# Modulation columns by PE transpose and vector reduce, head loops unrolled, startup loads reordered and late loads moved to the GpSimd queue

A Trainium2 kernel in raw Bass, reviewed for correctness before it was run.

## The reference

~~~python
import math
import jax
import jax.numpy as jnp
from jax import lax
import numpy as np
D_MODEL = 1024
BATCH = 1
SEQ = 128
DEPTH = 2
DEC_BATCH = 1
DEC_SEQ = 256
PAST_LEN = 128
GRID_W = 64
N_MIXERS = 2
N_HGRN_LAYERS = (DEPTH + 1) // 2
N_ATTN_LAYERS = DEPTH // 2
HGRN_HEADS = D_MODEL // 128
HGRN_DK = D_MODEL // HGRN_HEADS
HGRN_DV = D_MODEL // HGRN_HEADS
HGRN_CHUNK = 32
DIFF_HEADS = 8
DIFF_QK_DIM = D_MODEL // (2 * DIFF_HEADS)
DIFF_V_DIM = D_MODEL // DIFF_HEADS
ROPE_THETA = 10000.0
Q_BLOCK = 128
MOE_GROUPS = 4
MOE_EXPERTS_PER_GROUP = 4
MOE_N_EXPERTS = MOE_GROUPS * MOE_EXPERTS_PER_GROUP
MOE_TOP_K = 2
MOE_D_FF = D_MODEL // 2
EPS = 1e-6
kernel_name = "hybrid_hgrn2_diffattn_hmoe_diffusion_step"
def rmsnorm(x, g):
    xf = x.astype(jnp.float32)
    y = xf * lax.rsqrt(jnp.mean(xf * xf, axis=-1, keepdims=True) + EPS)
    return (y * g.astype(jnp.float32)).astype(x.dtype)
def modulation(cvec, w_ada, b_ada):
    m = jax.nn.silu(cvec) @ w_ada + b_ada
    return jnp.split(m, 6, axis=-1)
def hgrn2_chunk_scan(q, k, v, logf, s0):
    T = q.shape[-2]
    n = T // HGRN_CHUNK
    def chunks(a):
        a = a.reshape(a.shape[:-2] + (n, HGRN_CHUNK, a.shape[-1]))
        return jnp.moveaxis(a, -3, 0)
    causal = jnp.tril(jnp.ones((HGRN_CHUNK, HGRN_CHUNK), dtype=bool))[:, :, None]
    def step(S, inp):
        qc, kc, vc, gc = inp
        b = jnp.cumsum(gc, axis=-2)
        rel = b[..., :, None, :] - b[..., None, :, :]
        dec = jnp.exp(jnp.where(causal, rel, -jnp.inf))
        att = jnp.einsum('...td,...sd,...tsd->...ts', qc, kc, dec)
        o = att @ vc + jnp.einsum('...td,...dv->...tv', qc * jnp.exp(b), S)
        b_last = b[..., -1:, :]
        S_new = (jnp.exp(b_last[..., 0, :])[..., None] * S
                 + jnp.einsum('...sd,...sv->...dv', kc * jnp.exp(b_last - b), vc))
        return S_new, o
    s_fin, o = lax.scan(step, s0, (chunks(q), chunks(k), chunks(v), chunks(logf)))
    o = jnp.moveaxis(o, 0, -3)
    return o.reshape(o.shape[:-3] + (T, o.shape[-1])), s_fin
def hgrn2_mixer(u, w_in, lb, onorm_g, w_out, s0):
    Bn, T, _ = u.shape
    q, inp, zf, zb, g = jnp.split(u @ w_in, 5, axis=-1)
    def heads(a):
        return a.reshape(Bn, T, HGRN_HEADS, -1).transpose(0, 2, 1, 3).astype(jnp.float32)
    def bidir(a_f, a_b):
        return jnp.stack([heads(a_f), jnp.flip(heads(a_b), axis=2)], axis=1)
    z = bidir(zf, zb)
    lbd = lb.astype(jnp.float32).reshape(2, HGRN_HEADS, 1, HGRN_DK)
    logf = jnp.log(lbd + (1.0 - lbd) * jax.nn.sigmoid(z))
    k = (1.0 - lbd) * jax.nn.sigmoid(-z)
    o, s_fin = hgrn2_chunk_scan(bidir(q, q), k, bidir(inp, inp), logf, s0.astype(jnp.float32))
    o = o[:, 0] + jnp.flip(o[:, 1], axis=2)
    o = o.transpose(0, 2, 1, 3).astype(u.dtype)
    o = rmsnorm(o, onorm_g) * jax.nn.silu(g.reshape(Bn, T, HGRN_HEADS, HGRN_DV))
    return o.reshape(Bn, T, D_MODEL) @ w_out, s_fin.astype(u.dtype)
def diff_attn_qkv(u, w_qkv, qn_g, kn_g):
    Bn, T, _ = u.shape
    q, k, v = jnp.split(u @ w_qkv, 3, axis=-1)
    q = rmsnorm(q.reshape(Bn, T, DIFF_HEADS, 2, DIFF_QK_DIM), qn_g)
    k = rmsnorm(k.reshape(Bn, T, DIFF_HEADS, 2, DIFF_QK_DIM), kn_g)
    v = v.reshape(Bn, T, DIFF_HEADS, DIFF_V_DIM)
    return q, k, v
def diff_lambda(lam_p, layer_idx):
    lf = lam_p.astype(jnp.float32)
    lam_init = 0.8 - 0.6 * math.exp(-0.3 * layer_idx)
    lam = jnp.exp(jnp.sum(lf[0] * lf[1])) - jnp.exp(jnp.sum(lf[2] * lf[3])) + lam_init
    return lam, lam_init
def diff_attention(q, k, v, lam):
    Bn, Tq = q.shape[0], q.shape[1]
    nb = Tq // Q_BLOCK
    qb = jnp.moveaxis(q.reshape(Bn, nb, Q_BLOCK, DIFF_HEADS, 2, DIFF_QK_DIM), 1, 0)
    scale = DIFF_QK_DIM ** -0.5
    def block(qi):
        s = jnp.einsum('bqhcd,bkhcd->bhcqk', qi, k).astype(jnp.float32) * scale
        p = jax.nn.softmax(s, axis=-1)
        a = (p[:, :, 0] - lam * p[:, :, 1]).astype(v.dtype)
        return jnp.einsum('bhqk,bkhv->bqhv', a, v)
    o = lax.map(block, qb)
    return jnp.moveaxis(o, 0, 1).reshape(Bn, Tq, DIFF_HEADS, DIFF_V_DIM)
def diff_attn_out(o, subln_g, lam_init, w_out):
    Bn, T = o.shape[0], o.shape[1]
    o = rmsnorm(o, subln_g) * (1.0 - lam_init)
    return o.reshape(Bn, T, D_MODEL) @ w_out
def rope_1d(x, ang):
    x1, x2 = jnp.split(x, 2, axis=-1)
    c = jnp.cos(ang).astype(x.dtype)
    s = jnp.sin(ang).astype(x.dtype)
    return jnp.concatenate([x1 * c - x2 * s, x2 * c + x1 * s], axis=-1)
def axial_rope(x, ang_row, ang_col):
    xr, xc = jnp.split(x, 2, axis=-1)
    return jnp.concatenate([rope_1d(xr, ang_row), rope_1d(xc, ang_col)], axis=-1)
def hier_moe(u, w_group, b_group, w_expert, b_expert, w_gate, w_up, w_down):
    shp = u.shape
    xt = u.reshape(-1, D_MODEL)
    g_prob = jax.nn.softmax((xt @ w_group + b_group).astype(jnp.float32), axis=-1)
    g_w, g_idx = lax.top_k(g_prob, 1)
    e_logits = (xt @ w_expert + b_expert).astype(jnp.float32).reshape(-1, MOE_GROUPS, MOE_EXPERTS_PER_GROUP)
    e_sel = jnp.take_along_axis(e_logits, g_idx[:, :, None], axis=1)[:, 0]
    e_w, e_idx = lax.top_k(jax.nn.softmax(e_sel, axis=-1), MOE_TOP_K)
    e_w = e_w / jnp.sum(e_w, axis=-1, keepdims=True)
    expert_id = g_idx * MOE_EXPERTS_PER_GROUP + e_idx
    combine = jnp.sum(jax.nn.one_hot(expert_id, MOE_N_EXPERTS, dtype=jnp.float32)
                      * (g_w * e_w)[..., None], axis=1)
    h = jax.nn.silu(jnp.einsum('nd,edf->nef', xt, w_gate)) * jnp.einsum('nd,edf->nef', xt, w_up)
    h = h * combine.astype(h.dtype)[:, :, None]
    y = jnp.einsum('nef,efd->nd', h, w_down)
    return y.reshape(shp)
def setup_inputs(seed: int = 0) -> dict:
    key = jax.random.key(seed)
    ks = jax.random.split(key, 32)
    f32 = jnp.float32
    D = D_MODEL
    def nrm(k, shape, scale):
        return jax.random.normal(k, shape, f32) * scale
    return {
        "x_prompt": nrm(ks[0], (BATCH, SEQ, D), 1.0),
        "x_sample": nrm(ks[1], (DEC_BATCH, DEC_SEQ, D), 1.0),
        "c": nrm(ks[2], (DEC_BATCH, D), 1.0),
        "cache_k": nrm(ks[3], (DEC_BATCH, N_ATTN_LAYERS, PAST_LEN, DIFF_HEADS, 2, DIFF_QK_DIM), 1.0),
        "cache_v": nrm(ks[4], (DEC_BATCH, N_ATTN_LAYERS, PAST_LEN, DIFF_HEADS, DIFF_V_DIM), 1.0),
        "state_hgrn": nrm(ks[5], (DEC_BATCH, N_HGRN_LAYERS, 2, HGRN_HEADS, HGRN_DK, HGRN_DV), 0.5),
        "c_ctx": nrm(ks[6], (D,), 1.0),
        "norm_g": 1.0 + nrm(ks[7], (DEPTH, 2, D), 0.01),
        "w_ada": nrm(ks[8], (DEPTH, D, 6 * D), 0.5 * D ** -0.5),
        "b_ada": nrm(ks[9], (DEPTH, 6 * D), 0.01),
        "hgrn_w_in": nrm(ks[10], (N_HGRN_LAYERS, D, 5 * D), D ** -0.5),
        "hgrn_lb_logits": nrm(ks[11], (N_HGRN_LAYERS, 2, D), 0.5),
        "hgrn_onorm_g": 1.0 + nrm(ks[12], (N_HGRN_LAYERS, HGRN_DV), 0.01),
        "hgrn_w_out": nrm(ks[13], (N_HGRN_LAYERS, D, D), D ** -0.5),
        "attn_w_qkv": nrm(ks[14], (N_ATTN_LAYERS, D, 3 * D), D ** -0.5),
        "attn_qn_g": 1.0 + nrm(ks[15], (N_ATTN_LAYERS, DIFF_QK_DIM), 0.01),
        "attn_kn_g": 1.0 + nrm(ks[16], (N_ATTN_LAYERS, DIFF_QK_DIM), 0.01),
        "attn_lambda": nrm(ks[17], (N_ATTN_LAYERS, 4, DIFF_QK_DIM), 0.1),
        "attn_subln_g": 1.0 + nrm(ks[18], (N_ATTN_LAYERS, DIFF_V_DIM), 0.01),
        "attn_w_out": nrm(ks[19], (N_ATTN_LAYERS, D, D), D ** -0.5),
        "moe_w_group": nrm(ks[20], (DEPTH, D, MOE_GROUPS), D ** -0.5),
        "moe_b_group": nrm(ks[21], (DEPTH, MOE_GROUPS), 0.01),
        "moe_w_expert": nrm(ks[22], (DEPTH, D, MOE_N_EXPERTS), D ** -0.5),
        "moe_b_expert": nrm(ks[23], (DEPTH, MOE_N_EXPERTS), 0.01),
        "moe_w_gate": nrm(ks[24], (DEPTH, MOE_N_EXPERTS, D, MOE_D_FF), D ** -0.5),
        "moe_w_up": nrm(ks[25], (DEPTH, MOE_N_EXPERTS, D, MOE_D_FF), D ** -0.5),
        "moe_w_down": nrm(ks[26], (DEPTH, MOE_N_EXPERTS, MOE_D_FF, D), MOE_D_FF ** -0.5),
    }
def reference(x_prompt, x_sample, c, cache_k, cache_v, state_hgrn, c_ctx,
              norm_g, w_ada, b_ada,
              hgrn_w_in, hgrn_lb_logits, hgrn_onorm_g, hgrn_w_out,
              attn_w_qkv, attn_qn_g, attn_kn_g, attn_lambda, attn_subln_g, attn_w_out,
              moe_w_group, moe_b_group, moe_w_expert, moe_b_expert,
              moe_w_gate, moe_w_up, moe_w_down):
    Bp = x_prompt.shape[0]
    t_lat = x_sample.shape[1]
    rows = t_lat // GRID_W
    row = jnp.repeat(jnp.arange(rows), GRID_W).astype(jnp.float32)
    col = jnp.tile(jnp.arange(GRID_W), rows).astype(jnp.float32)
    half = DIFF_QK_DIM // 2
    inv_freq = ROPE_THETA ** (-jnp.arange(0, half, 2, dtype=jnp.float32) / half)
    ang_row = (row[:, None] * inv_freq).reshape(t_lat, 1, 1, -1)
    ang_col = (col[:, None] * inv_freq).reshape(t_lat, 1, 1, -1)
    lbs = jnp.cumsum(jax.nn.softmax(hgrn_lb_logits.astype(jnp.float32), axis=0), axis=0)
    lbs = lbs - lbs[0:1]
    xp, xs = x_prompt, x_sample
    new_k, new_v, new_s = [], [], []
    for i in range(DEPTH):
        j = i // N_MIXERS
        sh1p, sc1p, g1p, sh2p, sc2p, g2p = modulation(c_ctx, w_ada[i], b_ada[i])
        sh1s, sc1s, g1s, sh2s, sc2s, g2s = [m[:, None, :] for m in modulation(c, w_ada[i], b_ada[i])]
        hp = rmsnorm(xp, norm_g[i, 0]) * (1.0 + sc1p) + sh1p
        hs = rmsnorm(xs, norm_g[i, 0]) * (1.0 + sc1s) + sh1s
        if i % N_MIXERS == 0:
            s0 = jnp.zeros((Bp, 2, HGRN_HEADS, HGRN_DK, HGRN_DV), jnp.float32)
            yp, sp = hgrn2_mixer(hp, hgrn_w_in[j], lbs[j], hgrn_onorm_g[j], hgrn_w_out[j], s0)
            ys, _ = hgrn2_mixer(hs, hgrn_w_in[j], lbs[j], hgrn_onorm_g[j], hgrn_w_out[j], state_hgrn[:, j])
            new_s.append(sp)
        else:
            lam, lam_init = diff_lambda(attn_lambda[j], i)
            qp, kp, vp = diff_attn_qkv(hp, attn_w_qkv[j], attn_qn_g[j], attn_kn_g[j])
            yp = diff_attn_out(diff_attention(qp, kp, vp, lam), attn_subln_g[j], lam_init, attn_w_out[j])
            qs, ks_, vs = diff_attn_qkv(hs, attn_w_qkv[j], attn_qn_g[j], attn_kn_g[j])
            qs = axial_rope(qs, ang_row, ang_col)
            ks_ = axial_rope(ks_, ang_row, ang_col)
            k_all = jnp.concatenate([ks_, cache_k[:, j]], axis=1)
            v_all = jnp.concatenate([vs, cache_v[:, j]], axis=1)
            ys = diff_attn_out(diff_attention(qs, k_all, v_all, lam), attn_subln_g[j], lam_init, attn_w_out[j])
            new_k.append(kp)
            new_v.append(vp)
        xp = xp + g1p * yp
        xs = xs + g1s * ys
        hp = rmsnorm(xp, norm_g[i, 1]) * (1.0 + sc2p) + sh2p
        hs = rmsnorm(xs, norm_g[i, 1]) * (1.0 + sc2s) + sh2s
        xp = xp + g2p * hier_moe(hp, moe_w_group[i], moe_b_group[i], moe_w_expert[i], moe_b_expert[i],
                                 moe_w_gate[i], moe_w_up[i], moe_w_down[i])
        xs = xs + g2s * hier_moe(hs, moe_w_group[i], moe_b_group[i], moe_w_expert[i], moe_b_expert[i],
                                 moe_w_gate[i], moe_w_up[i], moe_w_down[i])
    return (xp, xs, jnp.stack(new_k, axis=1), jnp.stack(new_v, axis=1), jnp.stack(new_s, axis=1))
_drawn_inputs = setup_inputs
def setup_inputs(seed=0):
    import zlib
    import numpy as np
    out = dict(_drawn_inputs(seed))
    spreads = {}
    factors = {'state_hgrn': 4.336,
     'norm_g': 4.727,
     'b_ada': 2.819,
     'hgrn_onorm_g': 6.607,
     'attn_qn_g': 8.0,
     'attn_kn_g': 4.727,
     'attn_lambda': 5.179,
     'attn_subln_g': 7.648,
     'moe_b_group': 8.0,
     'moe_b_expert': 7.821}
    for name, (base, spread) in spreads.items():
        noise = np.random.default_rng([zlib.crc32(name.encode()), seed]).standard_normal(out[name].shape)
        drawn = base * np.exp(spread * noise) if base else spread * noise
        out[name] = jnp.asarray(drawn.astype(out[name].dtype))
    for name, factor in factors.items():
        out[name] = (out[name] * factor).astype(out[name].dtype)
    return out
~~~

## The kernel before

This version passed the check below.

Parts that the change does not touch are left out, as marked.

~~~python
from contextlib import ExitStack
import numpy as np
import concourse.bass as bass
from concourse import mybir
ALU = mybir.AluOpType
ACT = mybir.ActivationFunctionType
F32 = mybir.dt.float32
I32 = mybir.dt.int32
U8 = mybir.dt.uint8
X_AXIS = mybir.AxisListType.X
P = 128
D = 1024
KC = D // P
T = 3
TOK = T * P
HEADS = 8
LEVELS = 7
PAIRED = 5
EXPERTS = 16
GROUPS = 4
SLOTS = 64
PAIRS = EXPERTS // 2
DFF = 512
EPS = 1e-6
DQK = 64
GRID_W = 64
LAYER_IDX = 1
LAM_INIT = 0.8 - 0.6 * float(np.exp(-0.3 * LAYER_IDX))
NOT_HERE = 1000.0
RING = 6
COND = [(0, 0, 1), (1, 1, 3)]
CONST = {}
def const_layout():
    at = 0
    for name, n in (("ident", P), ("tri", P), ("iota", P), ("ones", P), ("selcol", 2),
                    ("rope", 2 * 2 * DQK), ("over", 5), ("first", 4), ("pad", 1)):
        CONST[name] = (at, at + n)
        at += n
    return at
N_CONST = const_layout()
def shape_constants():
    c = np.zeros((P, N_CONST), np.float32)
    def put(name, a):
        lo, hi = CONST[name]
        c[:, lo:hi] = np.asarray(a, np.float32).reshape(P, hi - lo)
    i = np.arange(P)
    put("ident", np.eye(P))
    put("tri", i[:, None] < i[None, :])
    put("iota", np.tile(i % SLOTS, (P, 1)))
    put("ones", np.ones((P, P)))
    of_cond = np.stack([(i % 32 == n) for n in range(2)], 1)
    put("selcol", of_cond)
    half = DQK // 2
    inv = (np.float32(10000.0) ** (-np.arange(0, half, 2, dtype=np.float32) / np.float32(half))).astype(np.float32)
    rope = np.zeros((P, 2, 2, 2, 2, half // 2), np.float64)
    for t in range(2):
        pos = t * P + i
        for rc, coord in enumerate((pos // GRID_W, pos % GRID_W)):
            ang = (coord.astype(np.float32)[:, None] * inv).astype(np.float32).astype(np.float64)
            rope[:, t, 0, rc, 0] = rope[:, t, 0, rc, 1] = np.cos(ang)
            rope[:, t, 1, rc, 0] = -np.sin(ang)
            rope[:, t, 1, rc, 1] = np.sin(ang)
    put("rope", rope)
    put("over", np.tile(np.arange(1, 6) * SLOTS, (P, 1)))
    put("first", np.tile([4, 3, 2, 1], (P, 1)))
    masks = np.zeros((P, 2 * LEVELS + 1, P), np.uint8)
    s, t = i[:, None], i[None, :]
    for n in range(LEVELS):
# ... lines 69 to 83 left out
def trunk(nc, a, out):
    with ExitStack() as ctx:
        def sb(name, shape, dt=F32, within=ctx):
            return within.enter_context(nc.sbuf_tensor(name, shape, dt))
        def sem(name):
            return ctx.enter_context(nc.semaphore(name))
# ... lines 90 to 102 left out
        cT = sb("cT", [P, KC, 32])
        adaln = sb("adaln", [P, 12, 4, 2])
        mod = sb("mod", [P, 2, KC, 2])
        stat = sb("stat", [P, 3, 32])
        wr = sb("wr", [P, 2, KC, 20])
        br = sb("br", [20, 2])
        head_gain = sb("head_gain", [P, 2])
        qkn_g = sb("qkn_g", [P, 2, DQK])
        lam_in = sb("lam_in", [P, 4, DQK])
        lam = sb("lam", [P, 8])
        ssq = sb("ssq", [P, T * HEADS])
        bank = [ctx.enter_context(nc.psum_tensor(f"bank{b}", [P, 512], F32)) for b in range(8)]
        def const(name):
            return con[:, CONST[name][0]:CONST[name][1]]
        ident, tri, iota, ones = const("ident"), const("tri"), const("iota"), const("ones")
        selcol = const("selcol")
        rope = const("rope").rearrange("p (t s n) -> p t s n", t=2, s=2)
        def cols(slot):
            return ring[slot][:, :].rearrange("p (k n) -> p k n", k=KC)
        def head_cols(slot):
            return ring[slot][:, :].rearrange("p (k f n) -> p k f n", k=KC, f=4)
        def down_cols(slot):
            return ring[slot][:, :].rearrange("p (k n) -> p k n", k=4)
        full = [[sem(f"full{n}_{s}") for s in range(RING)] for n in range(2)]
        used = [[sem(f"used{n}_{s}") for s in range(RING)] for n in range(2)]
        own_dve = [sem(f"own_dve{n}") for n in range(2)]
        phase = sem("phase")
        x_in, mask_in, small_in, c_in, late_in = sem("x_in"), sem("mask_in"), sem("small_in"), sem("c_in"), sem("late_in")
        c_ready, c_sigmoid, zeroed = sem("c_ready"), sem("c_sigmoid"), sem("zeroed")
        small_T = sem("small_T")
# ... lines 133 to 148 left out
        S = [{k: sem(f"{k}{n}") for k in (
# ... lines 150 to 166 left out
        LATE = 16 * 13
        uses_before = [[5, 5, 2, 2, 5, 5], [3, 3, 3, 3, 4, 4]]
        full_before = [[80, 80, 32, 32, 272, 272], [48, 48, 48, 48, 64, 64]]
        def hgrn_memory(stack):
            def t(name, shape, dt=F32):
                return sb("hg_" + name, shape, dt, stack)
            return dict(raw=t("raw", [P, 2, 512]), s0=t("s0", [P, 2 * HEADS, P]), sout=t("sout", [P, 2 * HEADS, P]),
# ... lines 174 to 177 left out
                        s1=t("s1", [P, 2, P]), sg=t("sg", [P, 2, 512]))
        def attn_memory(stack):
            def t(name, shape, dt=F32):
                return sb("at_" + name, shape, dt, stack)
            return dict(raw=t("raw", [P, 2, 512]), qT=t("qT", [P, HEADS, T, P]), kT=t("kT", [P, HEADS, 4, P]),
                        v=t("v", [P, T + 1, D]))
        def moe_memory(stack):
            def t(name, shape, dt=F32):
                return sb("moe_" + name, shape, dt, stack)
# ... lines 187 to 198 left out
        HG, AT, MOE = mem["hgrn"], mem["attn"], mem["moe0"]
# ... lines 200 to 230 left out
        def _(sp):
            def ada(n, slot, blk, turn):
                if not isinstance(turn, int) or turn > 0:
                    sp.wait_ge(used[n][slot], turn)
                src = a["w_ada"][n].rearrange("(p k) (b n) -> p k b n", k=KC, b=12)
                sp.dma_start(cols(slot), src[:, :, blk, :]).then_inc(full[n][slot], 16)
            def block512(n, slot, w, blk, turn):
                sp.wait_ge(used[n][slot], turn)
                src = w.rearrange("(k p) (b n) -> p k b n", p=P, n=512)
                sp.dma_start(cols(slot), src[:, :, blk, :]).then_inc(full[n][slot], 16)
            def head(h, slot, turn):
                if not isinstance(turn, int) or turn > 0:
                    sp.wait_ge(used[0][slot], turn)
                src = a["hgrn_w_in"][0].rearrange("(k p) (f h n) -> p k f h n", p=P, f=5, h=HEADS)
                for f in range(4):
                    sp.dma_start(head_cols(slot)[:, :, f, :], src[:, :, f, h, :]).then_inc(full[0][slot], 16)
            def experts(n):
                def body(i, it, first, last):
                    for slot, (name, e) in enumerate((("moe_w_gate", 0), ("moe_w_up", 0), ("moe_w_gate", 1),
                                                      ("moe_w_up", 1), ("moe_w_down", 0), ("moe_w_down", 1))):
                        sp.wait_ge(used[n][slot], it + uses_before[n][slot])
                        src = a[name][n, 2 * i + e].rearrange("(k p) n -> p k n", p=P)
                        dst = cols(slot) if slot < 4 else down_cols(slot)
                        sp.dma_start(dst, src).then_inc(full[n][slot], 16)
                return expert_passes(sp, n, lambda p: None, body)
            x_rows = x[:, :, :]
            sp.dma_start(x_rows[:, 0, :], a["x_prompt"][0]).then_inc(x_in, 16)
            sp.dma_start(x_rows[:, 1:3, :], a["x_sample"][0].rearrange("(t p) d -> p t d", p=P)).then_inc(x_in, 16)
            for blk in range(4):
                ada(0, blk, blk, 0)
            sp.dma_start(masks[:, :, :].rearrange("p n t -> p (n t)"), a["const_mask"]).then_inc(mask_in, 16)
            sp.dma_start(HG["s0"][:, :, :], a["state_hgrn"][0, 0].rearrange("n h p v -> p (n h) v")).then_inc(hg["states_in"], 16)
            head(0, 4, 0)
            head(1, 5, 0)
            block512(0, 2, a["hgrn_w_in"][0], 8, 1)
            block512(0, 3, a["hgrn_w_in"][0], 9, 1)
            with sp.Fori(0, 3) as i:
                for b in range(2):
                    ada(0, b, 4 + 2 * i + b, i + 1)
                for b in range(2):
                    head(2 * i + 2 + b, 4 + b, i + 1)
            for b in range(2):
                ada(0, b, 10 + b, 4)
            for b in range(2):
                block512(0, 4 + b, a["hgrn_w_out"][0], b, 4)
            count = experts(0)
            for b in range(4):
                sp.wait_ge(used[0][b], count * PAIRS + uses_before[0][b])
                ada(1, b, b, 0)
            for b in range(2):
                sp.wait_ge(used[0][4 + b], count * PAIRS + uses_before[0][4 + b])
                src = a["attn_w_qkv"][0].rearrange("(k p) (b n) -> p k b n", p=P, n=512)
                sp.dma_start(cols(4 + b), src[:, :, b, :]).then_inc(full[1][4 + b], 16)
            for b in range(4):
                block512(1, b, a["attn_w_qkv"][0], 2 + b, 1)
# ... lines 286 to 290 left out
            need(sp, 1, "x_updated", 12)
            sp.dma_start(out["y_prompt"][0], x_rows[:, 0, :]).then_inc(y_out, 16)
            sp.dma_start(out["y_sample"][0].rearrange("(t p) d -> p t d", p=P), x_rows[:, 1:3, :]).then_inc(y_out, 16)
            sp.wait_ge(y_out, 32)
        @block.tensor
        def _(pe):
            mm = nc.tensor.matmul
            def ada_block(n, slot, turn, to):
                pe.wait_ge(full[n][slot], 16 * (turn + 1))
                for r in range(2):
                    for g in range(4):
                        last = mm(bank[to][32 * g:32 * g + 32, :], cT[:, 2 * g + r, :], cols(slot)[:, 2 * g + r, :],
                                  start=(r == 0), stop=(r == 1))
                last.then_inc(used[n][slot], 1)
            def turn_mod(n, blk, raw, b, to, count):
                need(pe, n, "mod_raw", count)
                for j in range(4):
                    last = mm(bank[to][:, 2 * j:2 * j + 2], raw[:, b, j * P:(j + 1) * P], selcol, start=True, stop=True)
                last.then_inc(S[n]["mod_T"], 1)
            def modulation(n, raw, blocks, pair=(6, 7)):
                for i, (blk, slot, turn) in enumerate(blocks):
                    if blk >= 4:
                        need(pe, n, "mod_raw", blk - 3)
                    ada_block(n, slot, turn, blk % 4)
                    if i >= 1:
                        last_turn(n, blk - 1, raw, pair)
                last_turn(n, blk, raw, pair)
            def last_turn(n, blk, raw, pair):
                if blk >= 2:
                    need(pe, n, "mod_cols", blk - 1)
                turn_mod(n, blk, raw, blk % 2, pair[blk % 2], blk + 1)
            def gate(n, raw, which):
                for q in range(4):
                    need(pe, n, "diag", 4 * which + q + 1)
                    mm(bank[q][:, :], ones, raw[:, q % 2, :], start=True, stop=True).then_inc(S[n]["gate_mm"], 1)
            def to_features(n, src, ready, count, name, banks=(0, 1, 2, 3)):
                done, act, dve = {"x": ("xT_done", "uT_act", "uT_dve"), "x2": ("xT2_done", "uT2_act", "uT2_dve"),
# ... lines 328 to 339 left out
            def w_out(n):
                need(pe, n, "oT_act", 4)
                need(pe, n, "oT_dve", 4)
                for half in range(2):
                    pe.wait_ge(full[n][4 + half], full_before[n][4])
                    for t in range(T):
                        m = 3 * half + t
# ... lines 347 to 351 left out
                        last.then_inc(S[n]["out_mm"], 1)
                    nc.tensor.drain().then_inc(used[n][4 + half], 1)
            def experts(n):
                s = S[n]
# ... lines 356 to 385 left out
                def full_slot(slot, it):
                    pe.wait_ge(full[n][slot], it * 16 + (full_before[n][slot] + 16))
                def gather(half, it):
                    if half == 0:
# ... lines 390 to 471 left out
            nc.tensor.transpose(bank[4][:, 0:32], small_rows[:, :], ident[0:32, 0:32])
            nc.tensor.transpose(bank[4][:, 32:128], bias_rows[:, :], ident[0:96, 0:96]).then_inc(small_T, 1)
            pe.wait_ge(c_ready, 1)
            raw = HG["raw"]
            modulation(0, raw, [(b, b, 0) for b in range(4)])
            to_features(0, xn, "xn_ready", T, "x")
            def proj(h, b, turn, part):
                w = head_cols(4 + b)
                if part == 0:
                    pe.wait_ge(full[0][4 + b], turn * 64 + 64)
                if part < 6:
                    f = (0, 2, 3)[part // 2]
# ... lines 484 to 490 left out
                else:
# ... lines 492 to 498 left out
                    if part == 8:
                        last.then_inc(used[0][4 + b], 1)
            def tiles3(to, lhs, rhs):
                for t in range(T):
                    last = mm(to[:, t * P:(t + 1) * P], lhs[:, t * P:(t + 1) * P], rhs[:, t * P:(t + 1) * P],
                              start=True, stop=True)
                return last
            def blocks3(to, lhs, rhs, size):
                for t in range(T):
                    for g in range(P // size):
                        here = slice(t * P + g * size, t * P + (g + 1) * size)
                        last = mm(to[g * size:(g + 1) * size, here], lhs[:, here], rhs[:, here], start=True, stop=True)
                return last
            def both3(to, kf, qf, kb, qb, half):
                for t in range(T):
                    for lo in range(t * P, t * P + P, 2 * half):
                        left, right = slice(lo, lo + half), slice(lo + half, lo + 2 * half)
                        at_left, at_right = lo % P, lo % P + half
                        mm(to[at_left:at_left + half, right], kf[:, left], qf[:, right], start=True, stop=True)
                        last = mm(to[at_right:at_right + half, left], kb[:, right], qb[:, left], start=True, stop=True)
                return last
            def scan(h, b, turn, following, before):
                q, kf, kb = HG["q"][:, b, :], HG["kf"][:, b, :], HG["kb"][:, b, :]
                pe.wait_ge(hg["q_ready"], h + 1)
                pe.wait_ge(hg["kd"], h + 1)
                pe.wait_ge(hg["att"], h)
                if isinstance(h, int) and h == 0:
                    tiles3(bank[4], HG["kd"], q).then_inc(hg["lev_f"], 1)
                    tiles3(bank[5], HG["kd"], q)
                else:
                    blocks3(bank[4], HG["kd"], q, 32).then_inc(hg["lev_f"], 1)
                if before is not None:
                    turn_mod(0, None, raw, 1 - b, 6, before + 5)
                if following:
                    following(0)
                for n in range(LEVELS):
# ... lines 535 to 560 left out
                pe.wait_ge(hg["o_out"], h)
                mm(bank[7][:, 0:P], HG["att"][:, 0:P], HG["v"][:, b, 0, :], start=True, stop=True)
                if following:
                    following(8)
                pe.wait_ge(hg["states"], h + 1)
                for t, (sf, sbk) in ((1, (HG["s0"][:, h, :], HG["s1"][:, 1, :])),
                                     (2, (HG["s1"][:, 0, :], HG["s0"][:, h + HEADS, :]))):
                    to, here = bank[7][:, t * P:(t + 1) * P], slice(t * P, (t + 1) * P)
                    mm(to, HG["att"][:, here], HG["v"][:, b, t, :], start=True, stop=False)
                    mm(to, HG["qaf"][:, here], sf, start=False, stop=False)
                    last = mm(to, HG["qab"][:, here], sbk, start=False, stop=True)
                last.then_inc(hg["o_done"], 1)
                ada_block(0, b, turn + 1, 6)
            need(pe, 0, "uT_act", 4)
            need(pe, 0, "uT_dve", 4)
            need(pe, 0, "mod_ready", 1)
            pe.wait_ge(hg["states_in"], 16)
            for part in range(9):
                proj(0, 0, 0, part)
            scan(0, 0, 0, lambda part: proj(1, 1, 0, part), None)
            scan(1, 1, 0, lambda part: proj(2, 0, 1, part), 0)
            with pe.Fori(1, 3) as i:
                scan(i * 2, 0, i, lambda part: proj(i * 2 + 1, 1, i, part), i * 2 - 1)
                scan(i * 2 + 1, 1, i, lambda part: proj(i * 2 + 2, 0, i + 1, part), i * 2)
            scan(6, 0, 3, lambda part: proj(7, 1, 3, part), 5)
            scan(7, 1, 3, None, 6)
            turn_mod(0, 11, raw, 1, 6, 12)
            for half in range(2):
                pe.wait_ge(full[0][2 + half], 32)
                for t in range(T):
                    m = 3 * half + t
                    if m >= 2:
                        pe.wait_ge(hg["silu_g"], m - 1)
                    for k in range(KC):
                        last = mm(bank[4 + m % 2][:, :], uT[:, k, t * P:(t + 1) * P], cols(2 + half)[:, k, :],
                                  start=(k == 0), stop=(k == KC - 1))
                    last.then_inc(hg["g_mm"], 1)
            nc.tensor.drain().then_inc(used[0][2], 1)
            nc.tensor.drain().then_inc(used[0][3], 1)
            pe.wait_ge(late_in, LATE)
            gate(0, raw, 0)
            need(pe, 0, "gate_ready", 4)
# ... lines 603 to 624 left out
            for m, slot in enumerate((4, 5, 0, 1, 2, 3)):
                pe.wait_ge(full[1][slot], 16 if slot >= 4 else 32)
                for t in range(T):
                    b = 3 * m + t
# ... lines 629 to 637 left out
                    if 1 <= b <= 12:
                        turn_heads(b - 1)
                nc.tensor.drain().then_inc(used[1][slot], 1)
            pe.wait_ge(at["v_ready"], 6)
            pe.wait_ge(at["qkT"], 12)
# ... lines 643 to 702 left out
        def _(act):
            A = nc.scalar.activation
# ... lines 705 to 710 left out
            def modulate(n, done, name, banks=(0, 1, 2, 3)):
                for k in range(0, KC, 2):
# ... lines 713 to 716 left out
                    last.then_inc(S[n][name], 1)
            def raw_out(n, raw, b, to, slot, uses, turned):
                act.wait_ge(used[n][slot], uses)
                if turned is not None:
                    need(act, n, "mod_T", turned)
                A(raw[:, b, :], bank[to][:, :], ACT.Copy).then_inc(S[n]["mod_raw"], 1)
            def gate_out(n, base, banks=(0, 1, 2, 3)):
                for c in range(2):
# ... lines 725 to 734 left out
            def experts(n):
# ... lines 736 to 749 left out
                def body(i, it, first, last):
                    for e in range(2):
# ... lines 752 to 755 left out
                        A(m["sg"][:, e, :], bank[2 + e][:, 0:256], ACT.Silu).then_inc(s["silu"], 1)
                    if not last:
                        rows(it + 1)
                    act.wait_ge(s["hT_done"], it + 1)
# ... lines 760 to 763 left out
                    for slot in (4, 5):
                        act.wait_ge(used[n][slot], it + (uses_before[n][slot] + 1))
                    A(m["oe"][:, 1, :], bank[4][:, :], ACT.Copy).then_inc(s["oe_ready"], 1)
                expert_passes(act, n, lambda p: rows(p * PAIRS), body)
            act.dma_start(c_raw[:, 0, :], a["c_ctx"].rearrange("(p k) -> p k", k=KC)).then_inc(c_in, 16)
            act.dma_start(c_raw[:, 1, :], a["c"][0].rearrange("(p k) -> p k", k=KC)).then_inc(c_in, 16)
            act.dma_start(con[:, :], a["const_f"]).then_inc(small_in, 16)
            act.dma_start(small_rows[0:32, :], a["norm_g"].rearrange("l n (k p) -> (l n k) p", p=P)).then_inc(small_in, 16)
            act.dma_start(bias_rows[:, :], a["b_ada"].rearrange("l (k p) -> (l k) p", p=P)).then_inc(small_in, 16)
            for n in range(2):
                act.dma_start(wr[:, n, :, 0:4], a["moe_w_group"][n].rearrange("(k p) e -> p k e", p=P)).then_inc(late_in, 16)
                act.dma_start(wr[:, n, :, 4:20], a["moe_w_expert"][n].rearrange("(k p) e -> p k e", p=P)).then_inc(late_in, 16)
                act.dma_start(br[0:4, n:n + 1], a["moe_b_group"][n].rearrange("(e o) -> e o", o=1)).then_inc(late_in, 16)
                act.dma_start(br[4:20, n:n + 1], a["moe_b_expert"][n].rearrange("(e o) -> e o", o=1)).then_inc(late_in, 16)
            act.dma_start(head_gain[:, 0:1], a["hgrn_onorm_g"].rearrange("o d -> d o")).then_inc(late_in, 16)
            act.dma_start(head_gain[:, 1:2], a["attn_subln_g"].rearrange("o d -> d o")).then_inc(late_in, 16)
            act.dma_start(qkn_g[:, 0, :], a["attn_qn_g"].partition_broadcast(P)[:, 0, :]).then_inc(late_in, 16)
            act.dma_start(qkn_g[:, 1, :], a["attn_kn_g"].partition_broadcast(P)[:, 0, :]).then_inc(late_in, 16)
            act.dma_start(lam_in[:, :, :], a["attn_lambda"][0].partition_broadcast(P)).then_inc(late_in, 16)
            act.wait_ge(c_in, 32)
            A(c_sig[:, :, :], c_raw[:, :, :], ACT.Sigmoid).then_inc(c_sigmoid, 1)
            act.wait_ge(x_in, 32)
            squares(0, "squares")
            root(0, "mean_ready", "root")
            for blk in range(4):
                raw_out(0, HG["raw"], blk % 2, blk, blk, 1, blk - 1 if blk >= 2 else None)
            need(act, 0, "mod_ready", 1)
            modulate(0, "xT_done", "uT_act")
            def head_out(h, b, heads_done):
                act.wait_ge(hg["qzz"], h * 3 + 1)
                if heads_done is not None:
                    act.wait_ge(hg["o_done"], heads_done)
                A(HG["q"][:, b, :], bank[0][:, 0:TOK], ACT.Copy).then_inc(hg["q_ready"], 1)
                act.wait_ge(hg["qzz"], h * 3 + 2)
                A(HG["ff"][:, b, :], bank[1][:, 0:TOK], ACT.Sigmoid)
                A(HG["kf"][:, b, :], bank[1][:, 0:TOK], ACT.Sigmoid, scale=-1.0).then_inc(hg["zf_ready"], 1)
                act.wait_ge(hg["qzz"], h * 3 + 3)
                A(HG["fb"][:, b, :], bank[2][:, 0:TOK], ACT.Sigmoid)
                A(HG["kb"][:, b, :], bank[2][:, 0:TOK], ACT.Sigmoid, scale=-1.0).then_inc(hg["zb_ready"], 1)
            def rest_out(h, b, turn):
                act.wait_ge(hg["kbT"], h + 1)
                A(HG["kbT"][:, :, :], bank[6][:, :], ACT.Copy).then_inc(hg["kbT_ready"], 1)
                raw_out(0, HG["raw"], b, 6, b, turn + 2, h + 3)
            head_out(0, 0, None)
            with act.Fori(0, 3) as i:
                head_out(i * 2 + 1, 1, i * 2)
                rest_out(i * 2, 0, i)
                head_out(i * 2 + 2, 0, i * 2 + 1)
                rest_out(i * 2 + 1, 1, i)
            head_out(7, 1, 6)
            rest_out(6, 0, 3)
            rest_out(7, 1, 3)
            act.wait_ge(hg["states"], 8)
            act.dma_start(out["new_state"][0, 0].rearrange("n h p v -> p (n h) v"), HG["sout"][:, :, :]).then_inc(hg["state_out"], 16)
# ... lines 818 to 910 left out
        def _(dve):
            v = nc.vector
            own = Chain(dve, own_dve[0])
            def mean(n, ready, name):
                need(dve, n, ready, T)
                v.tensor_scalar(stat[:, 1, 0:T], stat[:, 0, 0:T], 1.0 / D, EPS, ALU.mult, ALU.add)\
                    .then_inc(S[n][name], 1)
            def normalise(n, root, name):
                need(dve, n, root, 1)
                own(v.reciprocal(stat[:, 0, 8:8 + T], stat[:, 2, 0:T]))
                for t in range(T):
                    v.tensor_scalar(xn[:, t, :], x[:, t, :], stat[:, 0, 8 + t:9 + t], None, ALU.mult)\
                        .then_inc(S[n][name], 1)
            def block_columns(n, blk, to, count):
                need(dve, n, "mod_T", count)
                here = (bass.ds(blk, 1) if not isinstance(blk, int) else slice(blk, blk + 1))
                bias = bias_col[:, 48 * n:48 * n + 48].rearrange("p (b j) -> p b j", j=4)[:, here, :]
                v.tensor_tensor(adaln[:, here, :, :], bank[to][:, 0:8].rearrange("p (b j c) -> p b j c", b=1, c=2),
                                bias.unsqueeze(3).broadcast_to([P, 1, 4, 2]), ALU.add).then_inc(S[n]["mod_cols"], 1)
            parts = adaln[:, :, :, :].rearrange("p (a b) j c -> p a (b j) c", b=2)
            def columns(n, norm, first_part, blocks):
                need(dve, n, "mod_cols", blocks)
                g = small[:, 16 * n + 8 * norm:16 * n + 8 * norm + 8].unsqueeze(2).broadcast_to([P, KC, 2])
                v.tensor_copy(mod[:, 0, :, :], parts[:, first_part, :, :])
                v.scalar_tensor_tensor(mod[:, 1, :, :], parts[:, first_part + 1, :, :], 1.0, g, ALU.add, ALU.mult)\
                    .then_inc(S[n]["mod_ready"], 1)
            def gate_diagonals(n, raw, part, which):
                need(dve, n, "mod_cols", 12)
                need(dve, n, "mod_T", 12)
                for q in range(4):
# ... lines 941 to 959 left out
            def update_x(n, tmp):
                for m in range(6):
# ... lines 962 to 967 left out
                    own(v.tensor_tensor(tmp[:, m % 2, :], bank[4 + m % 2][:, :], gates[:, c, here], ALU.mult))
                    v.tensor_tensor(x[:, t, here], x[:, t, here], tmp[:, m % 2, :], ALU.add).then_inc(S[n]["x_updated"], 1)
            def head_mean(n, sums):
                v.tensor_scalar(stat[:, 1, 0:24], sums, 1.0 / P, EPS, ALU.mult, ALU.add).then_inc(S[n]["o_mean"], 1)
            def head_norm(n, tmp):
                for t in range(T):
# ... lines 974 to 987 left out
            def experts(n):
# ... lines 989 to 995 left out
                need(dve, n, "logit_mm", 1)
                v.tensor_scalar(m["lT"][:, :], bank[4][0:20, 0:TOK], br[:, n:n + 1], None, ALU.add).then_inc(s["logit_biased"], 1)
                for q in range(1, 6, 2):
                    need(dve, n, "h_T", q + 1)
# ... lines 1000 to 1004 left out
                def b4(a1):
                    return a1.unsqueeze(2).broadcast_to([P, T, 4])
                def first_of(values, top, to, tmp, tmp1):
                    own(v.tensor_tensor(t4[:, tmp, :, :], values, b4(top), ALU.is_equal))
                    own(v.tensor_tensor(t4[:, tmp, :, :], t4[:, tmp, :, :], first, ALU.mult))
# ... lines 1010 to 1074 left out
                def accumulate(t, it):
                    dve.wait_ge(s["y_ready"], it * 3 + (t + 1))
                    for half in range(2):
                        here = m["acc"][:, t, 512 * half:512 * half + 512]
                        v.tensor_tensor(here, here, bank[6 + half][:, :], ALU.add).then_inc(s["acc_done"], 1)
                def body(i, it, first, last):
                    weights(i, it)
# ... lines 1082 to 1132 left out
            def scan(h, b, turn, before):
# ... lines 1134 to 1149 left out
                for n in range(LEVELS):
# ... lines 1151 to 1163 left out
                    v.tensor_tensor(kv[:, :, 0, :], kv[:, :, 0, :],
                                    pair[:, :, 1].unsqueeze(2).broadcast_to([P, blocks, half]), ALU.mult)\
                        .then_inc(hg["qa_f"], 1)
                    take(bank[4], n).then_inc(hg["free_f"] if n < LEVELS - 1 else hg["att"], 1)
                    if n < PAIRED:
                        dve.wait_ge(hg["free_f"], h * 7 + (n + 2))
# ... lines 1170 to 1180 left out
                v.scalar_tensor_tensor(HG["s1"][:, 0, :], HG["s0"][:, h, :], own_scan, bank[6][:, 2 * P:3 * P],
                                       ALU.mult, ALU.add)
                v.scalar_tensor_tensor(HG["s1"][:, 1, :], HG["s0"][:, h + HEADS, :], HG["tb"][:, 380:381],
                                       bank[6][:, 3 * P:4 * P], ALU.mult, ALU.add).then_inc(hg["states"], 1)
                dve.wait_ge(hg["o_done"], h + 1)
                v.tensor_copy(xn[:, :, bass.ds(h * P, P)], bank[7][:, 0:TOK].rearrange("p (t n) -> p t n", t=T))\
                    .then_inc(hg["o_out"], 1)
            dve.wait_ge(hg["states_in"], 16)
            scan(0, 0, 0, None)
            scan(1, 1, 0, 0)
            with dve.Fori(1, 3) as i:
                scan(i * 2, 0, i, i * 2 - 1)
                scan(i * 2 + 1, 1, i, i * 2)
            scan(6, 0, 3, 5)
            scan(7, 1, 3, 6)
            block_columns(0, 11, 6, 12)
            dve.wait_ge(hg["o_out"], 8)
            dve.wait_ge(late_in, LATE)
            head_norm(0, HG["s0"][:, 0:8, :].rearrange("p h d -> p (h d)"))
            head_norm_end(0, None)
            for m in range(6):
                half, t = divmod(m, T)
                here = xn[:, t, 512 * half:512 * half + 512]
                dve.wait_ge(hg["silu_g"], m + 1)
                v.tensor_tensor(here, here, HG["sg"][:, m % 2, :], ALU.mult).then_inc(hg["gated"], 1)
            gate_diagonals(0, HG["raw"], 2, 0)
            columns(0, 1, 3, 12)
# ... lines 1208 to 1224 left out
            own(v.tensor_tensor(lt, l4[:, :, 0, :], l4[:, :, 1, :], ALU.mult))
            v.tensor_reduce(lam[:, 0:2], lt, X_AXIS, ALU.add).then_inc(at["lam_sum"], 1)
            own(v.tensor_scalar(head_gain[:, 1:2], head_gain[:, 1:2], 1.0 - LAM_INIT, None, ALU.mult))
            groups = 512 // DQK
# ... lines 1229 to 1277 left out
            def difference(u):
# ... lines 1279 to 1289 left out
                v.scalar_tensor_tensor(AT["a"][:, u % 2, 0:n], probs[:, 1, :], stat[:, 2, 18 + e:19 + e], probs[:, 0, :],
                                       ALU.mult, ALU.add).then_inc(at["diff"], 1)
            def attended(u):
                h, t = units[u]
# ... lines 1294 to 1319 left out
        def _(pool):
            g = nc.gpsimd
            def scan(h, b):
                q, fb, kb = HG["q"][:, b, :], HG["fb"][:, b, :], HG["kb"][:, b, :]
                pool.wait_ge(hg["o_done"], h)
                pool.wait_ge(hg["zb_ready"], h + 1)
                g.tensor_tensor(HG["kd"][:, :], HG["kf"][:, b, :], kb, ALU.add).then_inc(hg["kd"], 1)
                g.tensor_tensor(HG["qab"][:, :], q, fb, ALU.mult).then_inc(hg["qa_b"], 1)
                tot, lo = fb, 0
                for n in range(LEVELS):
                    half, blocks = 1 << n, TOK >> (n + 1)
                    if n < PAIRED:
                        pool.wait_ge(hg["lev_b"], h * PAIRED + (n + 1))
                    else:
                        pool.wait_ge(hg["lev_f"], h * 8 + (n + 2))
                    pair = tot.rearrange("p (b two) -> p b two", two=2)
                    new = HG["tb"][:, lo:lo + blocks]
                    g.tensor_tensor(new, pair[:, :, 0], pair[:, :, 1], ALU.mult)
                    qv = HG["qab"][:, :].rearrange("p (b two l) -> p b two l", two=2, l=half)
                    kv = kb.rearrange("p (b two l) -> p b two l", two=2, l=half)
                    g.tensor_tensor(qv[:, :, 0, :], qv[:, :, 0, :],
                                    pair[:, :, 1].unsqueeze(2).broadcast_to([P, blocks, half]), ALU.mult)
                    g.tensor_tensor(kv[:, :, 1, :], kv[:, :, 1, :],
                                    pair[:, :, 0].unsqueeze(2).broadcast_to([P, blocks, half]), ALU.mult)\
                        .then_inc(hg["qa_b"], 1)
                    tot, lo = new, lo + blocks
            with pool.Fori(0, 4) as i:
                scan(i * 2, 0)
                scan(i * 2 + 1, 1)
            meet(pool, 0)
            meet(pool, 1)
            meet(pool, 2)
_INS = ["x_prompt", "x_sample", "c", "cache_k", "cache_v", "state_hgrn", "c_ctx", "norm_g", "w_ada", "b_ada",
        "hgrn_w_in", "hgrn_onorm_g", "hgrn_w_out", "attn_w_qkv", "attn_qn_g", "attn_kn_g",
        "attn_lambda", "attn_subln_g", "attn_w_out", "moe_w_group", "moe_b_group", "moe_w_expert", "moe_b_expert",
        "moe_w_gate", "moe_w_up", "moe_w_down"]
_OUTS = [("y_prompt", (1, P, D)), ("y_sample", (1, 2 * P, D)), ("new_k", (1, 1, P, HEADS, 2, DQK)),
         ("new_v", (1, 1, P, HEADS, P)), ("new_state", (1, 1, 2, HEADS, P, P))]
def kernel(**inputs):
    import numpy as _np
    import concourse.bacc as _bacc
    from concourse import mybir as _mybir
    from concourse.bass_utils import run_bass_kernel_spmd as _run
    nc = _bacc.Bacc("TRN2", target_bir_lowering=False, num_devices=1)
# ... lines 1364 to 1367 left out
    for name, value in data.items():
        v = _np.ascontiguousarray(value)
        arrays[f"in_{name}"] = v
        aps[name] = nc.dram_tensor(f"in_{name}", v.shape, _mybir.dt.from_np(v.dtype), kind="ExternalInput").ap()
    for name, shape in _OUTS:
        outs[name] = nc.dram_tensor(f"out_{name}", shape, _mybir.dt.float32, kind="ExternalOutput").ap()
# ... lines 1374 to 1377 left out
~~~

## The change

The change shortens the startup and the HGRN phase. Each modulation block is turned with four full transposes, and VectorE then sums the four row-group partials, so the `selcol` constant and its narrow matmuls disappear. The head loops of all engines become Python loops with constant wait values. The first weight block and head 0 are loaded earlier, TensorE waits for the recurrent state only where head 0's scan begins, and the thirteen small late loads move from the ScalarE queue to the GpSimd queue behind the first weight blocks.

~~~diff
--- before.py
+++ after.py
@@ -31,9 +31,9 @@
 COND = [(0, 0, 1), (1, 1, 3)]
 CONST = {}
 def const_layout():
     at = 0
-    for name, n in (("ident", P), ("tri", P), ("iota", P), ("ones", P), ("selcol", 2),
+    for name, n in (("ident", P), ("tri", P), ("iota", P), ("ones", P),
                     ("rope", 2 * 2 * DQK), ("over", 5), ("first", 4), ("pad", 1)):
         CONST[name] = (at, at + n)
         at += n
     return at
@@ -47,10 +47,8 @@
     put("ident", np.eye(P))
     put("tri", i[:, None] < i[None, :])
     put("iota", np.tile(i % SLOTS, (P, 1)))
     put("ones", np.ones((P, P)))
-    of_cond = np.stack([(i % 32 == n) for n in range(2)], 1)
-    put("selcol", of_cond)
     half = DQK // 2
     inv = (np.float32(10000.0) ** (-np.arange(0, half, 2, dtype=np.float32) / np.float32(half))).astype(np.float32)
     rope = np.zeros((P, 2, 2, 2, 2, half // 2), np.float64)
     for t in range(2):
@@ -114,9 +112,8 @@
         bank = [ctx.enter_context(nc.psum_tensor(f"bank{b}", [P, 512], F32)) for b in range(8)]
         def const(name):
             return con[:, CONST[name][0]:CONST[name][1]]
         ident, tri, iota, ones = const("ident"), const("tri"), const("iota"), const("ones")
-        selcol = const("selcol")
         rope = const("rope").rearrange("p (t s n) -> p t s n", t=2, s=2)
         def cols(slot):
             return ring[slot][:, :].rearrange("p (k n) -> p k n", k=KC)
         def head_cols(slot):
@@ -253,19 +250,20 @@
                         dst = cols(slot) if slot < 4 else down_cols(slot)
                         sp.dma_start(dst, src).then_inc(full[n][slot], 16)
                 return expert_passes(sp, n, lambda p: None, body)
             x_rows = x[:, :, :]
+            ada(0, 0, 0, 0)
             sp.dma_start(x_rows[:, 0, :], a["x_prompt"][0]).then_inc(x_in, 16)
             sp.dma_start(x_rows[:, 1:3, :], a["x_sample"][0].rearrange("(t p) d -> p t d", p=P)).then_inc(x_in, 16)
-            for blk in range(4):
+            for blk in range(1, 4):
                 ada(0, blk, blk, 0)
+            head(0, 4, 0)
             sp.dma_start(masks[:, :, :].rearrange("p n t -> p (n t)"), a["const_mask"]).then_inc(mask_in, 16)
             sp.dma_start(HG["s0"][:, :, :], a["state_hgrn"][0, 0].rearrange("n h p v -> p (n h) v")).then_inc(hg["states_in"], 16)
-            head(0, 4, 0)
             head(1, 5, 0)
             block512(0, 2, a["hgrn_w_in"][0], 8, 1)
             block512(0, 3, a["hgrn_w_in"][0], 9, 1)
-            with sp.Fori(0, 3) as i:
+            for i in range(3):
                 for b in range(2):
                     ada(0, b, 4 + 2 * i + b, i + 1)
                 for b in range(2):
                     head(2 * i + 2 + b, 4 + b, i + 1)
@@ -304,9 +302,9 @@
                 last.then_inc(used[n][slot], 1)
             def turn_mod(n, blk, raw, b, to, count):
                 need(pe, n, "mod_raw", count)
                 for j in range(4):
-                    last = mm(bank[to][:, 2 * j:2 * j + 2], raw[:, b, j * P:(j + 1) * P], selcol, start=True, stop=True)
+                    last = nc.tensor.transpose(bank[to][:, j * P:(j + 1) * P], raw[:, b, j * P:(j + 1) * P], ident)
                 last.then_inc(S[n]["mod_T"], 1)
             def modulation(n, raw, blocks, pair=(6, 7)):
                 for i, (blk, slot, turn) in enumerate(blocks):
                     if blk >= 4:
@@ -521,9 +519,10 @@
                 q, kf, kb = HG["q"][:, b, :], HG["kf"][:, b, :], HG["kb"][:, b, :]
                 pe.wait_ge(hg["q_ready"], h + 1)
                 pe.wait_ge(hg["kd"], h + 1)
                 pe.wait_ge(hg["att"], h)
-                if isinstance(h, int) and h == 0:
+                if h == 0:
+                    pe.wait_ge(hg["states_in"], 16)
                     tiles3(bank[4], HG["kd"], q).then_inc(hg["lev_f"], 1)
                     tiles3(bank[5], HG["kd"], q)
                 else:
                     blocks3(bank[4], HG["kd"], q, 32).then_inc(hg["lev_f"], 1)
@@ -573,14 +572,13 @@
                 ada_block(0, b, turn + 1, 6)
             need(pe, 0, "uT_act", 4)
             need(pe, 0, "uT_dve", 4)
             need(pe, 0, "mod_ready", 1)
-            pe.wait_ge(hg["states_in"], 16)
             for part in range(9):
                 proj(0, 0, 0, part)
             scan(0, 0, 0, lambda part: proj(1, 1, 0, part), None)
             scan(1, 1, 0, lambda part: proj(2, 0, 1, part), 0)
-            with pe.Fori(1, 3) as i:
+            for i in range(1, 3):
                 scan(i * 2, 0, i, lambda part: proj(i * 2 + 1, 1, i, part), i * 2 - 1)
                 scan(i * 2 + 1, 1, i, lambda part: proj(i * 2 + 2, 0, i + 1, part), i * 2)
             scan(6, 0, 3, lambda part: proj(7, 1, 3, part), 5)
             scan(7, 1, 3, None, 6)
@@ -769,18 +767,8 @@
             act.dma_start(c_raw[:, 1, :], a["c"][0].rearrange("(p k) -> p k", k=KC)).then_inc(c_in, 16)
             act.dma_start(con[:, :], a["const_f"]).then_inc(small_in, 16)
             act.dma_start(small_rows[0:32, :], a["norm_g"].rearrange("l n (k p) -> (l n k) p", p=P)).then_inc(small_in, 16)
             act.dma_start(bias_rows[:, :], a["b_ada"].rearrange("l (k p) -> (l k) p", p=P)).then_inc(small_in, 16)
-            for n in range(2):
-                act.dma_start(wr[:, n, :, 0:4], a["moe_w_group"][n].rearrange("(k p) e -> p k e", p=P)).then_inc(late_in, 16)
-                act.dma_start(wr[:, n, :, 4:20], a["moe_w_expert"][n].rearrange("(k p) e -> p k e", p=P)).then_inc(late_in, 16)
-                act.dma_start(br[0:4, n:n + 1], a["moe_b_group"][n].rearrange("(e o) -> e o", o=1)).then_inc(late_in, 16)
-                act.dma_start(br[4:20, n:n + 1], a["moe_b_expert"][n].rearrange("(e o) -> e o", o=1)).then_inc(late_in, 16)
-            act.dma_start(head_gain[:, 0:1], a["hgrn_onorm_g"].rearrange("o d -> d o")).then_inc(late_in, 16)
-            act.dma_start(head_gain[:, 1:2], a["attn_subln_g"].rearrange("o d -> d o")).then_inc(late_in, 16)
-            act.dma_start(qkn_g[:, 0, :], a["attn_qn_g"].partition_broadcast(P)[:, 0, :]).then_inc(late_in, 16)
-            act.dma_start(qkn_g[:, 1, :], a["attn_kn_g"].partition_broadcast(P)[:, 0, :]).then_inc(late_in, 16)
-            act.dma_start(lam_in[:, :, :], a["attn_lambda"][0].partition_broadcast(P)).then_inc(late_in, 16)
             act.wait_ge(c_in, 32)
             A(c_sig[:, :, :], c_raw[:, :, :], ACT.Sigmoid).then_inc(c_sigmoid, 1)
             act.wait_ge(x_in, 32)
             squares(0, "squares")
@@ -804,9 +792,9 @@
                 act.wait_ge(hg["kbT"], h + 1)
                 A(HG["kbT"][:, :, :], bank[6][:, :], ACT.Copy).then_inc(hg["kbT_ready"], 1)
                 raw_out(0, HG["raw"], b, 6, b, turn + 2, h + 3)
             head_out(0, 0, None)
-            with act.Fori(0, 3) as i:
+            for i in range(3):
                 head_out(i * 2 + 1, 1, i * 2)
                 rest_out(i * 2, 0, i)
                 head_out(i * 2 + 2, 0, i * 2 + 1)
                 rest_out(i * 2 + 1, 1, i)
@@ -922,12 +910,12 @@
                     v.tensor_scalar(xn[:, t, :], x[:, t, :], stat[:, 0, 8 + t:9 + t], None, ALU.mult)\
                         .then_inc(S[n][name], 1)
             def block_columns(n, blk, to, count):
                 need(dve, n, "mod_T", count)
-                here = (bass.ds(blk, 1) if not isinstance(blk, int) else slice(blk, blk + 1))
-                bias = bias_col[:, 48 * n:48 * n + 48].rearrange("p (b j) -> p b j", j=4)[:, here, :]
-                v.tensor_tensor(adaln[:, here, :, :], bank[to][:, 0:8].rearrange("p (b j c) -> p b j c", b=1, c=2),
-                                bias.unsqueeze(3).broadcast_to([P, 1, 4, 2]), ALU.add).then_inc(S[n]["mod_cols"], 1)
+                bias = bias_col[:, 48 * n + 4 * blk:48 * n + 4 * blk + 4].unsqueeze(2).broadcast_to([P, 4, 2])
+                parts_of = bank[to][:, :].rearrange("p (j g r) -> p j r g", j=4, g=4)[:, :, 0:2, :]
+                own(v.tensor_reduce(adaln[:, blk, :, :], parts_of, X_AXIS, ALU.add))
+                v.tensor_tensor(adaln[:, blk, :, :], adaln[:, blk, :, :], bias, ALU.add).then_inc(S[n]["mod_cols"], 1)
             parts = adaln[:, :, :, :].rearrange("p (a b) j c -> p a (b j) c", b=2)
             def columns(n, norm, first_part, blocks):
                 need(dve, n, "mod_cols", blocks)
                 g = small[:, 16 * n + 8 * norm:16 * n + 8 * norm + 8].unsqueeze(2).broadcast_to([P, KC, 2])
@@ -1187,9 +1175,9 @@
                     .then_inc(hg["o_out"], 1)
             dve.wait_ge(hg["states_in"], 16)
             scan(0, 0, 0, None)
             scan(1, 1, 0, 0)
-            with dve.Fori(1, 3) as i:
+            for i in range(1, 3):
                 scan(i * 2, 0, i, i * 2 - 1)
                 scan(i * 2 + 1, 1, i, i * 2)
             scan(6, 0, 3, 5)
             scan(7, 1, 3, 6)
@@ -1342,9 +1330,20 @@
                     g.tensor_tensor(kv[:, :, 1, :], kv[:, :, 1, :],
                                     pair[:, :, 0].unsqueeze(2).broadcast_to([P, blocks, half]), ALU.mult)\
                         .then_inc(hg["qa_b"], 1)
                     tot, lo = new, lo + blocks
-            with pool.Fori(0, 4) as i:
+            pool.wait_ge(full[0][3], 16)
+            for n in range(2):
+                pool.dma_start(wr[:, n, :, 0:4], a["moe_w_group"][n].rearrange("(k p) e -> p k e", p=P)).then_inc(late_in, 16)
+                pool.dma_start(wr[:, n, :, 4:20], a["moe_w_expert"][n].rearrange("(k p) e -> p k e", p=P)).then_inc(late_in, 16)
+                pool.dma_start(br[0:4, n:n + 1], a["moe_b_group"][n].rearrange("(e o) -> e o", o=1)).then_inc(late_in, 16)
+                pool.dma_start(br[4:20, n:n + 1], a["moe_b_expert"][n].rearrange("(e o) -> e o", o=1)).then_inc(late_in, 16)
+            pool.dma_start(head_gain[:, 0:1], a["hgrn_onorm_g"].rearrange("o d -> d o")).then_inc(late_in, 16)
+            pool.dma_start(head_gain[:, 1:2], a["attn_subln_g"].rearrange("o d -> d o")).then_inc(late_in, 16)
+            pool.dma_start(qkn_g[:, 0, :], a["attn_qn_g"].partition_broadcast(P)[:, 0, :]).then_inc(late_in, 16)
+            pool.dma_start(qkn_g[:, 1, :], a["attn_kn_g"].partition_broadcast(P)[:, 0, :]).then_inc(late_in, 16)
+            pool.dma_start(lam_in[:, :, :], a["attn_lambda"][0].partition_broadcast(P)).then_inc(late_in, 16)
+            for i in range(4):
                 scan(i * 2, 0)
                 scan(i * 2 + 1, 1)
             meet(pool, 0)
             meet(pool, 1)
~~~

## The check

The check is the build for the chip, then a run in the instruction-level simulator with its race detector on. The run must end, and the outputs must be finite and agree with the reference within bounds. The ways it can end:

A. it passes
B. a data race: two accesses to the same memory (SBUF, PSUM or DRAM) that nothing orders, a PSUM bank conflict among them
C. a semaphore race: a wait that different increments can meet, or an increment or clear that is not ordered with a wait and can change what the wait sees
D. deadlock or hang: instructions wait on each other for ever, whether the build finds the cycle, the simulator stops, or the run times out
E. NaN or inf turns up in an output or on the way
F. wrong values: finite, but they differ from the reference by more than the check allows
G. a read of memory that was never written or still holds another tile's data, or an access out of bounds
H. the build refuses the kernel: no space, an operand or instruction that the hardware rules do not allow, or a check of the builder such as low-precision accumulation
I. the chip stops the program with an error

## The review, before the run

**Wider PSUM footprint of `turn_mod` (most risk).** It used to write columns 0:8 of its bank and now writes all 512.
- In the scan the bank is 6. The previous scan ended with `ada_block(0, b, turn + 1, 6)`, which already overwrote all 512 columns on all 128 partitions. `need(pe, n, "mod_raw", count)` then waits until ScalarE has copied them out, so nothing live remains.
- The DVE reads of states in bank 6 precede that `ada_block`, through `pe.wait_ge(hg["states"], h + 1)`.
- The later `kbT` contents fill `bank[6][:, :]`, so they already had to be ordered after the DVE read of columns 0:8. `mod_cols` still rises once per block. It now rises on the add, after `own` has waited for the reduce, so the bank read is finished by then.
- The first four blocks use banks 6 and 7, which are fresh. `need(pe, n, "mod_cols", blk - 1)` protects their reuse, and `mod_ready` stands between them and the scan's use of banks 6 and 7.
- For layer 1 the `pair` argument and its neighbours are out of sight. Data parked in columns 8 and up of a pair bank would now be lost. This place deserves the least trust.

**Index arithmetic.**
- `ada_block` puts condition c of group g on partition 32g + c. After the transpose, feature n of sub-block j lies at partition n, column 128j + 32g + c.
- The view `"p (j g r) -> p j r g"` has r = 32. Cutting r to 0:2 gives [P, 4, 2, 4], and reducing X leaves [P, 4, 2], the shape of `adaln[:, blk, :, :]`.
- The bias slice `48 * n + 4 * blk` equals the old (b j) view. The sum is the old one: four fp32 partials plus bias.
- All partitions of `raw` are defined, because M = 32 for each of the four groups. The transpose is fp32 into fp32, as elsewhere in the kernel.

**Same-engine dependency.** The reduce writes `adaln` and the add reads it, with `own(...)` between them. A static chain count would not survive a hardware loop, but the DVE head loop is now `for i in range(1, 3)`. The visible calls pass an integer `blk`.

**Loop unrolling.**
- Trip ranges are unchanged: SP 3, PE 1..2, ACT 3, DVE 1..2, Pool 4.
- The lambdas capture `i` but are called inside the same iteration.
- Waits at value 0, such as `head_out(1, 1, 0)` and Pool's `o_done` at h = 0, already had accepted counterparts in PE's `wait_ge(hg["att"], 0)`.
- Buffers indexed by b are protected across heads by semaphores (`o_done`, `used`, `mod_T`), not by a loop edge.

**`states_in`.** PE's first visible read of `HG["s0"]` is in the output part of `scan(0)`, after the moved wait. `proj` does not use it. DVE keeps its own wait.

**Late loads.**
- The count is 2 × 4 + 5 = 13 DMAs, or 208 = `LATE`. PE and DVE wait for the full sum.
- The new wait `pool.wait_ge(full[0][3], 16)` is met only by block 3's load. The second load into slot 3 waits for `used[0][3]` ≥ 1, which PE gives only after seeing 16. SP issues the first load unconditionally, so there is no cycle.
- The destinations are separate persistent tensors. The loads do not transpose, so the GpSimd queue can carry them. The largest has 1024 short runs, which is modest.

**SP order.** Only independent loads move. Each has its own semaphore and slot, and the turn-0 loads need no `used` wait.

**Constants.** `selcol` leaves both the layout and the filling code. The total goes from 780 to 778 columns, and the other names follow `CONST`. A leftover use in unseen code would fail the build, but the visible code has none.

**Numerics and NaN.** Nothing new: unused rows of `cT` are zeroed, and the reduce reads only written columns.

Chances: A 0.79, B 0.07, C 0.03, D 0.03, E 0.01, F 0.03, G 0.01, H 0.03, I 0.00.

Forecast: A.

## The result

The version passed the check. It also gave the right result on a Trainium2 chip.

## Which parts matter

Each of these was run through the same check:

- the change without its part at lines 773 to 808 (from `for n in range(2):`) of the kernel before: failed with a data race ("RaceCondition: Single-core race (core 0) / WRITE(wr) without proper synchronization with prior op WRITE(wr) that updates late_in to 16, but this WRITE only waited on late_in >= 0. Both are SDMA packets (numbered per (queue, engine) ring, over the whole run, in the order their producers registered them): prior is packets on HWDGE queue of Activation (qActDynamicHW) engines 0,1,2,3,4,5,6,7,8,9,10,11,12,13,14,15 (#5 on engine 0); current is packets on SWDGE queue 0 (qPoolDynamic) engines 0,1,2,3,4,5,6,7,8,9,10,11,12,13,14,15 (#0 on engine 0): different DMA ")
- the change without its part at lines 926 to 1346 (from `here = (bass.ds(blk, 1) if not isinstance(blk, int) else slice(blk, bl`) of the kernel before: deadlocked ("DeadlockException: Deadlock detected! / simulate(): machine quiescent with 52 timeline(s) still parked — deadlock: /   core 0 I-127: parked on SemWait { wait: SyncWait { sync_type: semaphore, id: 114, ant_name: Some("used0_2"), wait_mode: sem_ge_imm, wait_value: Some(2), wait_reg: None }, receive_overhead_ns: 0 }")

## Why

The full version passed, and the same kernel gave the right result on a Trainium2 chip. The risky places hold for these reasons.

**Late loads.** The kernel before issued the thirteen late DMAs from ScalarE. The new one issues the same thirteen from GpSimd, so `late_in` still ends at 13 × 16 = 208, which is `LATE`. Two runs show that the removal and the insertion must go together.

- With the ScalarE part (lines 773 to 808) left as it was, both queues write `wr`. The detector reports a write on `qPoolDynamic` against a prior one on `qActDynamicHW`. `pool.wait_ge(full[0][3], 16)` orders GpSimd after weight block 3, not after ScalarE's loads.
- With the part at lines 926 to 1346 as before, neither engine issues the loads and `late_in` stays at 0. The run deadlocks.

The printed line of that deadlock is a wait for `used0_2` ≥ 2.

- Waiter: the visible code that fits is SP's first expert load into slot 2, `sp.wait_ge(used[n][slot], it + uses_before[n][slot])` with `it` 0 and `uses_before` 2. It comes after the same waits for 5 on slots 0 and 1. If this is the waiter, those were met, so PE had finished the last head's `ada_block`.
- Holder: on PE, the second increment is `nc.tensor.drain().then_inc(used[0][2], 1)`. It stands after the silu-gate matmuls, which wait on `silu_g` from m = 2, and before PE's own `pe.wait_ge(late_in, LATE)`.
- Root: on DVE, `dve.wait_ge(late_in, LATE)` stands before every `gated` increment.

So SP waits for PE, PE most likely for ScalarE's `silu_g`, and ScalarE for DVE. The ScalarE link is in lines left out. The other 51 parked timelines are not printed.

**Bank 6.** `turn_mod` now fills all 512 columns instead of 8. Inside a scan, the data it overwrites is the result of the previous `ada_block(0, b, turn + 1, 6)`, which itself covers 4 × 32 partitions and 512 columns. `need(pe, n, "mod_raw", count)` waits until ScalarE has copied that out. A transpose placed before this wait could overwrite unread data (not run).

**Layout.** `ada_block` puts condition c of row group g on partition 32g + c. After the transpose this is column 128j + 32g + c of the feature's partition. The view `"p (j g r) -> p j r g"` cut to `0:2` has shape [P, 4, 2, 4], and the reduce over the last axis adds the four groups, as `selcol` did. Producer and consumer must change together: the old reader takes columns 0:8, which are now rows 0 to 7 of group 0 in sub-block 0. No run shows that failure by itself, because the second reduced run stopped without comparing outputs.

**Reduce, then add.** Both touch `adaln[:, blk, :, :]` on one engine. `own(v.tensor_reduce(...))` puts the chain's wait between them (as its use elsewhere suggests; `Chain` is not printed), and `mod_cols` rises only on the add, after the bank has been read. The Trainium skill's VectorE page says that the pipeline drain alone does not make such a same-engine read safe. Leaving out `own` is not run.

**`states_in` and slot 3.** PE waits for the state at the start of head 0's scan, before its visible reads of `HG["s0"]`. The first load into slot 3 is unconditional. The second needs `used[0][3]`, which PE gives only after seeing 16, so GpSimd's wait is met by block 3 alone.

The evidence does not settle whether each loop had to be unrolled. Both reduced runs bundle loops with the late loads, so neither isolates them.

## On a chip

This version was also run on a Trainium2 chip and gave the right result there. A simulator pass by itself leaves timing open: the Trainium skill's SBUF page says that DMAs issued from GpSimd can wait for descriptors while VectorE holds the shared port pair, which now concerns the late loads. No timings are shown.

## The review in hindsight

The review was right, with A at 0.79. Two steps decided it. One was the bank 6 argument: the previous `ada_block` already covers the whole bank, and `mod_raw` stands before the transposes. The other was the column count 128j + 32g + c against the view `"p (j g r) -> p j r g"`.

Its count of late loads, "2 × 4 + 5 = 13 DMAs, or 208 = `LATE`", is the point that both reduced runs bear on: a second set of loads races, and no set at all deadlocks. It did not say that removing the loads from ScalarE is what keeps two queues from writing `wr`, though the diff shows the removal.

One sentence goes further than the printed code: "A static chain count would not survive a hardware loop". `Chain` is not printed and no run isolates that case, so the claim stays plausible but unshown. The forecast does not depend on it, since the visible DVE head loop is unrolled.

Naming layer 1's `pair` banks as the least trusted place was reasonable, because those lines are left out. The pass shows no conflict there.

## What to carry to other kernels

When DMAs move from one engine's queue to another, check that they are removed at the old place and present at the new one, and that the semaphore total still equals the waits. The runs above show a write race when both sets exist and a deadlock when neither does. The reported waiter may stand on a semaphore that the moved code never touches, so follow the engines back from it. When a producer's layout in PSUM changes, check the wider footprint against the last reader of the bank, and recompute the consumer's view.
